# A change to a kernel

A Trainium2 kernel in Tile for eight cores. Each change is traced through the code before it is run; then its result is given, and at the end why.

## The inputs

From the reference program:

~~~python
D_MODEL = 1024
BATCH = 1
SEQ = 4096
DEPTH = 1
MEM_LEN = 256
EPS = 1e-6
LRU_WIDTH = D_MODEL
LRU_HEADS = 8
LRU_HEAD_DIM = LRU_WIDTH // LRU_HEADS
CONV_WIDTH = 4
LRU_C = 8.0
GLA_HEADS = 4
GLA_DV = D_MODEL // 8
GLA_DK = GLA_DV // 2
GLA_V_WIDTH = GLA_HEADS * GLA_DV
GLA_K_WIDTH = GLA_HEADS * GLA_DK
GLA_RANK = 16
GLA_TAU = 16.0
GLA_CHUNK = 64
XA_HEADS = 4
XA_HEAD_DIM = D_MODEL // 8
XA_WIDTH = XA_HEADS * XA_HEAD_DIM
MIX_WIDTH = LRU_WIDTH + GLA_V_WIDTH + XA_WIDTH
IN_SIZES = (LRU_WIDTH, GLA_K_WIDTH, GLA_K_WIDTH, GLA_V_WIDTH, GLA_RANK, XA_WIDTH, MIX_WIDTH)
IN_WIDTH = LRU_WIDTH + 2 * GLA_K_WIDTH + GLA_V_WIDTH + GLA_RANK + XA_WIDTH + MIX_WIDTH
kernel_name = "hybrid_rglru_gla_memxattn_parallel_heads"
_first_inputs = setup_float32
_narrow_inputs = setup_float32
~~~

The reference program's inputs, by name, type and shape, before any split over the cores:

~~~text
x: bfloat16 [1, 4096, 1024]
mem: bfloat16 [1, 256, 1024]
norm_g: bfloat16 [1, 1024]
mem_norm_g: bfloat16 [1, 1024]
w_in: bfloat16 [1, 1024, 4624]
conv_w: bfloat16 [1, 4, 1024]
conv_b: bfloat16 [1, 1024]
lru_w_a: bfloat16 [1, 8, 128, 128]
lru_b_a: bfloat16 [1, 8, 128]
lru_w_i: bfloat16 [1, 8, 128, 128]
lru_b_i: bfloat16 [1, 8, 128]
lru_lambda: bfloat16 [1, 1024]
gla_w_g2: bfloat16 [1, 16, 256]
gla_b_g: bfloat16 [1, 256]
gla_norm_g: bfloat16 [1, 512]
w_mem_kv: bfloat16 [1, 1024, 1024]
w_out: bfloat16 [1, 2048, 1024]
final_norm_g: bfloat16 [1024]
~~~

## The kernel

This version passes the check below. Lines that stand in the diff are not repeated here, as marked.

~~~python
import contextlib
import numpy as np
import concourse.bass as bass
from concourse import mybir
from concourse.libnrt import PhysicalAddress, get_dma_mask_from_physical, logical_to_physical_core_id
ACT = mybir.ActivationFunctionType
ALU = mybir.AluOpType
AX = mybir.AxisListType
F32 = mybir.dt.float32
F32R = mybir.dt.float32r
BF16 = mybir.dt.bfloat16
F16 = mybir.dt.float16
U8 = mybir.dt.uint8
ALL = ("core_a", "core_b", "hbm")
GROUPS = [list(range(8))]
T = 512
NB = 4
EPS = 1e-6
def input_shard_spec():
    return {"x": (None, ALL, None), "w_mem_kv": (None, None, ALL)}
def _tables():
    import ml_dtypes
    ident = np.eye(128, dtype=np.float32)
    j = np.arange(128)[:, None]
    i = np.arange(128)[None, :]
    cm = np.tile((j <= i).astype(np.uint8)[:, None, :], (1, 4, 1)).reshape(128, 512)
    sm = np.ones((128, 512), np.float32)
    sm[:, ::128] = 0.0
    rk = np.zeros((8, 128, 88), np.float32)
    for p in range(8):
        rk[p, :, p] = 1.0
        if p > 0:
            rk[p, :, 8 + p - 1] = 1.0
        rk[p, :, 16:24] = (np.arange(8) < p)
        for r in range(8):
            for r2 in range(8):
                rk[p, :, 24 + r * 8 + r2] = 1.0 if r < r2 < p else 0.0
    return ident.astype(ml_dtypes.bfloat16), ident.astype(np.float16), cm, sm, rk
def kernel(tc, ins, outs):
    nc = tc.nc
    es = contextlib.ExitStack()
    with es:
        E = mybir.EngineType
# ... lines 44 to 62 stand in the diff
    ps = es.enter_context(tc.psum_pool(name="ps", bufs=1))
    wpool = es.enter_context(tc.sbuf_pool(name="wp", bufs=5))
    wk = es.enter_context(tc.sbuf_pool(name="wk", bufs=2))
    lru_cm = tc.sbuf_pool(name="lru", bufs=1)
    lru = lru_cm.__enter__()
    early_cm = tc.sbuf_pool(name="early", bufs=1)
    early = early_cm.__enter__()
    def pt(shape, dt, tag, name):
        return ps.tile(shape, dt, tag=tag, bufs=4, name=name)
    xs = wpool.tile([128, NB, 1024], BF16, tag="w", name="xs")
    xv = ins["x"][0].rearrange("(b p) d -> p b d", p=128)
    for b in range(NB):
        nc.sync.dma_start(out=xs[:, b, :], in_=xv[:, b, :])
    eps_t = cst.tile([128, 1], F32, name="eps_t")
    nc.vector.memset(eps_t[:], EPS)
    warm = cst.tile([128, 1], F32, name="warm")
    nc.scalar.activation(warm[:], eps_t[:], ACT.Sqrt)
    identh = cst.tile([128, 128], F16, name="identh")
    nc.scalar.dma_start(out=identh[:], in_=identh_d[:])
    ngr = cst.tile([16, 128], BF16, name="ngr")
    nc.scalar.dma_start(out=ngr[0:8, :], in_=ins["norm_g"][:].rearrange("o (k p) -> (o k) p", p=128))
    nc.scalar.dma_start(out=ngr[8:16, :], in_=ins["mem_norm_g"][:].rearrange("o (k p) -> (o k) p", p=128))
    ident = cst.tile([128, 128], BF16, name="ident")
    nc.scalar.dma_start(out=ident[:], in_=ident_d[:])
    win = ins["w_in"][0].rearrange("(k p) n -> p k n", p=128)
    def load_w(c0, n, parts=1):
        t = wpool.tile([128, 8, n], BF16, tag="w", name=f"w{c0}")
        s = n // parts
        for i in range(parts):
            nc.sync.dma_start(out=t[:, :, i * s:(i + 1) * s], in_=win[:, :, c0 + i * s:c0 + (i + 1) * s])
        return t
    wu = [load_w(0, 512, 2)]
    memx = wpool.tile([128, 2, 1024], BF16, tag="w", name="memx")
    nc.sync.dma_start(out=memx[:], in_=ins["mem"][0].rearrange("(b p) d -> p b d", p=128))
    wkv = cst.tile([128, 8, 128], BF16, name="wkv")
    nc.sync.dma_start(out=wkv[:], in_=ins["w_mem_kv"][0].rearrange("(k p) n -> p k n", p=128))
    wu.append(load_w(512, 512))
    prow = cst.tile([128, 128], BF16, name="prow")
    nc.gpsimd.memset(prow[:], 0.0)
    PO = {}
    r0 = 0
    def prm(name, ap, n):
        nonlocal r0
        nc.gpsimd.dma_start(out=prow[r0:r0 + n, :], in_=ap)
        PO[name] = r0
        r0 += n
    prm("cb", ins["conv_b"][:].rearrange("o (k p) -> (o k) p", p=128), 8)
    prm("cw", ins["conv_w"][0].rearrange("w (k p) -> (w k) p", p=128), 32)
    prm("ba", ins["lru_b_a"][0], 8)
    prm("bi", ins["lru_b_i"][0], 8)
    prm("lam", ins["lru_lambda"][:].rearrange("o (k p) -> (o k) p", p=128), 8)
    prm("bg", ins["gla_b_g"][:].rearrange("o (k p) -> (o k) p", p=128), 2)
    prm("gn", ins["gla_norm_g"][:].rearrange("o (k p) -> (o k) p", p=128), 4)
    wa = cst.tile([128, 8, 128], BF16, name="wa")
    wi = cst.tile([128, 8, 128], BF16, name="wi")
    nc.gpsimd.dma_start(out=wa[:], in_=ins["lru_w_a"][0].rearrange("h i j -> i h j"))
    nc.gpsimd.dma_start(out=wi[:], in_=ins["lru_w_i"][0].rearrange("h i j -> i h j"))
    wg2 = cst.tile([16, 256], BF16, name="wg2")
    nc.gpsimd.dma_start(out=wg2[:], in_=ins["gla_w_g2"][0])
    wgl = cst.tile([128, 8, 16], BF16, name="wgl")
    nc.gpsimd.dma_start(out=wgl[:], in_=win[:, :, 2048:2064])
    sm = cst.tile([128, 512], F32, name="sm")
    nc.gpsimd.dma_start(out=sm[:], in_=sm_d[:])
    pid = nc.gpsimd.partition_id()
    rk = cst.tile([128, 88], F32, name="rk")
    nc.gpsimd.dma_start(out=rk[:], in_=rk_d[bass.ds(pid, 1), :, :].rearrange("o p f -> (o p) f"))
    cm = cst.tile([128, 512], U8, name="cm")
    nc.sync.dma_start(out=cm[:], in_=cm_d[:])
    wqk = load_w(1024, 512)
    wv = load_w(1536, 512)
    wgx = load_w(2064, 512)
    fng = cst.tile([128, 1024], BF16, name="fng")
    nc.sync.dma_start(out=fng[:], in_=ins["final_norm_g"][:].partition_broadcast(128))
    ones = cst.tile([128, 1], BF16, name="ones")
    nc.vector.memset(ones[:], 1.0)
    mhalf = cst.tile([128, 16], F32, name="mhalf")
    nc.vector.memset(mhalf[:], -0.5)
    kdz = cst.tile([128, 4, T], BF16, name="kdz")
    nc.gpsimd.memset(kdz[:], 0.0)
    att = cst.tile([128, 4, T], BF16, name="att")
    nc.gpsimd.memset(att[:], 0.0)
    sz = cst.tile([128, 4, 2, 128], BF16, name="sz")
    gam = cst.tile([128, 16], F32, name="gam")
    def rstd_of(ss, n):
        rs = wk.tile([128, 1], F32, tag="rs", bufs=4, name="rs")
        nc.scalar.activation(rs[:], ss, ACT.Sqrt, bias=eps_t[:], scale=1.0 / n)
        rr = wk.tile([128, 1], F32, tag="rr", bufs=8, name="rr")
        nc.vector.reciprocal(rr[:], rs[:])
        return rr
    def sumsq(src):
        junk = early.tile([128, 1024], BF16, tag="junk", bufs=1, name="junk")
        ss = wk.tile([128, 1], F32, tag="ss", bufs=4, name="ss")
# ... lines 155 to 161 stand in the diff
        tp = pt([128, 8, 128], F16, "aux", "tp")
        for k in range(8):
            nc.tensor.transpose(tp[:, k, :], h[:, k * 128:(k + 1) * 128], identh[:])
        return tp
    def g_evac(tp, g0, dst):
        g = gam[:, g0:g0 + 8].unsqueeze(2).to_broadcast([128, 8, 128])
# ... lines 168 to 176 stand in the diff
        for k in range(8):
            nc.tensor.matmul(pu[m][:, sl], lhsT=wu[0][:, k, m * 128:(m + 1) * 128], rhs=hT[:, k, sl],
                             start=(k == 0), stop=(k == 7))
    srcs = [(xs[:, b, :], 0, hT[:, :, b * 128:(b + 1) * 128]) for b in range(NB)]
    srcs += [(memx[:, b, :], 8, mT[:, :, b * 128:(b + 1) * 128]) for b in range(2)]
    tps = {}
    for b in range(7):
        if b < 6:
            h = scaled(srcs[b][0], sumsq(srcs[b][0]))
            tps[b] = h_T(h)
        if b == 3:
            u_half(0, 0)
            u_half(1, 0)
# ... lines 190 to 195 stand in the diff
    nc.tensor.transpose(pp[:], prow[:], ident[:])
    par = cst.tile([128, 128], F32, name="par")
    nc.vector.tensor_copy(par[:], pp[:])
    hb = cst.tile([128, 16], F32, name="hb")
    nc.vector.tensor_scalar(hb[:], par[:, PO["ba"]:PO["ba"] + 16], 0.5, None, ALU.mult)
    nbg = cst.tile([128, 2], F32, name="nbg")
    nc.vector.tensor_scalar(nbg[:], par[:, PO["bg"]:PO["bg"] + 2], -1.0, None, ALU.mult)
# ... lines 203 to 212 stand in the diff
    def proj(w, off, n=128):
        p = pt([n, T], F32, "mm", "pmm")
        for k in range(8):
            nc.tensor.matmul(p[:], lhsT=w[:, k, off:off + n], rhs=hT[:, k, :], start=(k == 0), stop=(k == 7))
        return p
    uT = lru.tile([128, 8, 3 + T], BF16, name="uT")
    mlt = uT[:, :, 3:]
    uc = lru.tile([128, 8, T], BF16, tag="uc", name="uc")
    aa = lru.tile([128, 8, T], F32, name="aa")
    bx = lru.tile([128, 8, T], BF16, name="bx")
    sumr = cst.tile([128, 8], F32, name="sumr")
    hs = cst.tile([128, 24], BF16, name="hs")
    tcv = {}
    def uevac(m, p):
        nc.scalar.copy(uT[:, m, 3:], p[:])
        nc.gpsimd.tensor_copy(hs[:, 3 * m:3 * m + 3], uT[:, m, T:T + 3])
        w0 = PO["cw"] + m
        t = lru.tile([128, T], BF16, tag="tcv", bufs=3, name="tcv")
        nc.gpsimd.tensor_scalar(t[:, 3:], uT[:, m, 3:T], par[:, w0:w0 + 1], col("cb", m), ALU.mult, ALU.add)
        tcv[m] = t
    def conv(*ms):
        for kk in range(1, 4):
            for m in ms:
                w0 = PO["cw"] + m
                dst = uc[:, m, 3:] if kk == 3 else tcv[m][:, 3:]
                nc.vector.scalar_tensor_tensor(dst, uT[:, m, 3 + kk:kk + T], par[:, w0 + 8 * kk:w0 + 8 * kk + 1], tcv[m][:, 3:], ALU.mult, ALU.add)
    def gates(m):
        pr = pt([128, T], F32, "aux", "pr")
        nc.tensor.matmul(pr[:, 3:], lhsT=wa[:, m, :], rhs=uc[:, m, 3:], start=True, stop=True)
        pi = pt([128, T], F32, "aux", "pi")
        nc.tensor.matmul(pi[:, 3:], lhsT=wi[:, m, :], rhs=uc[:, m, 3:], start=True, stop=True)
        return pr, pi
# ... lines 245 to 262 stand in the diff
    kvs = cst.tile([128, 256], F32R, name="kvs")
    nc.scalar.copy(kvs[:], kvp[:])
    kva = cst.tile([128, 8, 256], F32R, name="kva")
    G = {}
    for m in range(4, 8):
        p = proj(wu[1], (m - 4) * 128)
        uevac(m, p)
        G[m - 4] = gates(m - 4)
        if m >= 5:
            tanhs(m - 5, G[m - 5])
        if m % 2:
            conv(m - 1, m)
    with tc.collective(replica_groups=GROUPS, shared_outs=[kva[:]], sems=1) as cc:
        inc = cc.remote_dma_broadcast_einops(kva[:], kvs[:], remote_sem=cc.sems[0], repeat="R p f -> S p R f")
        cc.wait_inc(cc.sems[0], inc, acquire=[kva[:]])
    hr = cst.tile([128, 8, 24], BF16, name="hr")
# ... lines 279 to 351 stand in the diff
    halo = wk.tile([128, 24], F32, tag="halo", bufs=1, name="halo")
    nc.vector.tensor_reduce(halo[:], hsel[:], AX.X, ALU.add)
    nc.vector.tensor_copy(uT[:, :, 0:3], halo[:].rearrange("p (m c) -> p m c", c=3))
    ct = wk.tile([128, 2, 8, 3], F32, tag="ct", bufs=1, name="ct")
    def wcol(name, k=0, n=8):
        return par[:, PO[name] + k:PO[name] + k + n].unsqueeze(2).to_broadcast([128, n, 3])
    for kk in range(4):
        nc.vector.tensor_tensor(ct[:, 1], uT[:, :, kk:kk + 3], wcol("cw", 8 * kk), ALU.mult)
        nc.vector.tensor_tensor(ct[:, 0] if kk < 3 else uc[:, :, 0:3], ct[:, 1], wcol("cb") if kk == 0 else ct[:, 0], ALU.add)
    ph = pt([128, 2, 8, 3], F32, "aux", "ph")
    for m in range(8):
        nc.tensor.matmul(ph[:, 0, m, :], lhsT=wa[:, m, :], rhs=uc[:, m, 0:3], start=True, stop=True)
# ... lines 364 to 371 stand in the diff
    sr3 = wk.tile([128, 8], F32, tag="sr3", bufs=1, name="sr3")
    nc.vector.tensor_reduce(sr3[:], ct[:, 0], AX.X, ALU.add)
    nc.vector.tensor_tensor(sumr[:], sumr[:], sr3[:], ALU.add)
    apre = wk.tile([128, 8], F32, tag="apre", bufs=1, name="apre")
    nc.vector.tensor_tensor(apre[:], sumr[:], cc1[:], ALU.mult)
    nc.vector.tensor_tensor(apre[:], apre[:], ccT[:], ALU.add)
    nc.scalar.activation(ae[:, :, 0], apre[:], ACT.Exp)
    nc.vector.scalar_tensor_tensor(ct[:, 0], ct[:, 0], 1.0, cc1[:].unsqueeze(2).to_broadcast([128, 8, 3]), ALU.add, ALU.mult)
    nc.scalar.activation(aa[:, :, 0:3], ct[:, 0], ACT.Exp)
    nc.scalar.activation(ct[:, 1], ct[:, 0], ACT.Exp, scale=2.0)
    nc.vector.tensor_scalar(mlt[:, :, 0:3], ct[:, 1], -0.25, 0.25, ALU.mult, ALU.add)
    nc.vector.scalar_tensor_tensor(bx[:, :, 0:3], bx[:, :, 0:3], 1.0, uc[:, :, 0:3], ALU.add, ALU.mult)
    early_cm.__exit__(None, None, None)
    qx = cst.tile([128, 4, T], F32R, name="qx")
    def qx_tile(h):
        p = proj(wgx, h * 128)
        nc.scalar.copy(qx[:, h, :], p[:])
    krT = cst.tile([128, 2, 4, 128], BF16, name="krT")
    for t in range(2):
        tp = pt([128, 4, 128], F32, "aux", "ktp")
        for c in range(4):
            for hh in range(2):
                nc.tensor.matmul(tp[:, c, :], lhsT=kdz[:, 2 * t + hh, c * 128:(c + 1) * 128], rhs=ident[:], start=(hh == 0), stop=(hh == 1))
        nc.scalar.copy(krT[:, t], tp[:])
    kv = cst.tile([128, 4, 2, 128], BF16, name="kv")
    qx_tile(0)
    for c in range(4):
        pk = pt([128, 2, 256], F32, "aux", "pk")
        for t in range(2):
            nc.tensor.matmul(pk[:, t, :], lhsT=krT[:, t, c, :], rhs=vs[:, c, t * 256:(t + 1) * 256], start=True, stop=True)
        for hh in range(2):
            sl = slice(64 * hh, 64 * hh + 64)
            nc.vector.tensor_tensor(kv[sl, c], pk[sl, :, hh * 128:(hh + 1) * 128],
                                    sdec[sl, 1, :, c:c + 1].to_broadcast([64, 2, 128]), ALU.mult)
    st = cst.tile([128, 2, 128], F32, name="st")
    for c in range(1, 4):
        for t in range(2):
            nc.vector.scalar_tensor_tensor(st[:, t, :], kv[:, 0, t, :] if c == 1 else st[:, t, :], sdec[:, 2, t, c:c + 1], kv[:, c, t, :], ALU.mult, ALU.add)
    gs = cst.tile([128, 130], F32, name="gs")
    nc.vector.tensor_copy(gs[:, 0:128].bitcast(BF16), st[:].rearrange("p t v -> p (t v)"))
    nc.vector.tensor_copy(gs[:, 128:130], ld[:])
    gr = cst.tile([128, 8, 130], F32, name="gr")
    with tc.collective(replica_groups=GROUPS, shared_outs=[gr[:]], sems=1) as cc:
# ... lines 415 to 426 stand in the diff
    wg = {i: load_w(2576 + 512 * i, 512) for i in (2, 0, 1, 3)}
    def gproj(m):
# ... lines 429 to 452 stand in the diff
    for t in range(2):
        nc.vector.tensor_tensor(wl[:, t], rk[:, 24:88].rearrange("p (r s) -> p r s", s=8),
# ... lines 455 to 461 stand in the diff
        for t in range(2):
            g = gr[:, r, t * 64:(t + 1) * 64].bitcast(BF16)
            if r == 0:
                nc.vector.tensor_scalar(s_in[:, t, :], g, wr[:, t, 0:1], None, ALU.mult)
            else:
# ... lines 467 to 478 stand in the diff
        for c in range(4):
            cs = slice(c * 128, c * 128 + 128)
            nc.tensor.matmul(po[:, cs], lhsT=sz[hl, c, h // 2, :], rhs=qd[hl, h // 2, cs], start=(c == 0), stop=False)
        for c in range(4):
            cs = slice(c * 128, c * 128 + 128)
# ... lines 484 to 550 stand in the diff
                nc.tensor.matmul(pscr[:, i, :], lhsT=qx[:, 2 * hp + i, b * 128:(b + 1) * 128], rhs=kva[:, 2 * hp + i, :], start=True, stop=True)
# ... lines 552 to 558 stand in the diff
            rsm = wk.tile([128, 2], F32, tag="rsm", bufs=4, name="rsm")
            nc.vector.reciprocal(rsm[:], sums[:])
            for i in range(2):
# ... lines 562 to 573 stand in the diff
        pxo = pt([128, 4, 128], F32, "aux", "pxo")
        for h in range(4):
            for mb in range(2):
                nc.tensor.matmul(pxo[:, h, :], lhsT=vmm[:, mb, h, :], rhs=pT[:, h, mb, :], start=(mb == 0), stop=(mb == 1))
        bs = slice(b * 128, b * 128 + 128)
        nc.vector.tensor_tensor(sg[:, 12:16, bs], pxo[:], sg[:, 12:16, bs], ALU.mult)
    def op_mm(p, b, n, k0, k1):
        bs = slice(b * 128, b * 128 + 128)
# ... lines 582 to 621 stand in the diff
~~~

## The check

Each version is built for the chip and then run in the instruction-level simulator with its race detector on. The run must end, and the outputs must be finite and agree with the reference within bounds. A version can fail by a data race, a semaphore race, a deadlock, NaN or inf, wrong values, a read of memory that it has not written, or a refusal by the build. The simulator fills memory that was never written with NaN and refuses most reads of bytes that still belong to an earlier tile. Tile gives a tile its slot at its first write; tiles of one tag take their slots in the order in which the code first writes them, while other ready work may be reordered; a deadlock over slots is found when the kernel is built. The race detector takes semaphore waits and drains, with what follows from them, as order. Queue order serves between TensorE's matmuls and transposes, except in the row-tile case below; on another engine it does not order a compute instruction's write after an earlier compute instruction's read, whatever the distance. It also counts as data races, when nothing orders them, two engines on one PSUM bank and 32-partition quadrant, reads included; two matmuls from different row tiles of one tiling mode into one bank and quadrant; and two Pool instructions in which different Q7 cores both read or both write the same 16 partitions, the cores being counted from each operand's start partition. A wait on an engine's compute instruction covers its earlier compute instructions. Most reads of SBUF or PSUM bytes last written under another tensor's name are refused, padding included.

## Change 1, to the kernel above

~~~diff
--- before.py
+++ after.py
@@ -44,19 +44,18 @@
         es.enter_context(tc.manual_schedule(engines={E.PE, E.Activation, E.DVE}))
         _body(tc, nc, es, ins, outs[0])
 def _to_rank0(tc, cc, rec, src):
-    total = 0
-    masks = {}
     for arm in tc.SwitchCoreId([mybir.EngineType.Pool], n=128):
         rank = arm.logical % 8
-        dst = logical_to_physical_core_id(arm.logical - rank, arm.node_id_4, trn_type="TRN2")
-        mask = get_dma_mask_from_physical(int(arm) % 128, dst)
-        pa = PhysicalAddress.from_phys(dst)
-        masks[int(arm)] = mask
-        cc.remote_dma(rec[:, rank, :], src[:], remote_sem=cc.sems[0], pid=pa.pnc, routing_id=pa.rid, dma_engine_mask=mask)
+        group = [logical_to_physical_core_id(arm.logical - rank + r, arm.node_id_4, trn_type="TRN2") for r in range(8)]
+        mask = get_dma_mask_from_physical(group[rank], group[0])
+        pa = PhysicalAddress.from_phys(group[0])
+        for n in range(2):
+            cc.remote_dma(rec[:, rank, n * 512:(n + 1) * 512], src[:, n], remote_sem=cc.sems[n],
+                          pid=pa.pnc, routing_id=pa.rid, dma_engine_mask=mask)
         if rank == 0:
-            group = [logical_to_physical_core_id(arm.logical + r, arm.node_id_4, trn_type="TRN2") for r in range(8)]
-            n = sum(bin(get_dma_mask_from_physical(g, dst)).count("1") for g in group)
-            cc.wait_inc(cc.sems[0], n, acquire=[rec[:]])
+            inc = sum(bin(get_dma_mask_from_physical(g, group[0])).count("1") for g in group)
+            for n in range(2):
+                cc.wait_inc(cc.sems[n], inc, acquire=[rec[:, :, n * 512:(n + 1) * 512]])
 def _body(tc, nc, es, ins, out):
     ident_d, identh_d, cm_d, sm_d, rk_d = [nc.inline_tensor(a, name=f"tab{i}") for i, a in enumerate(_tables())]
     cst = es.enter_context(tc.sbuf_pool(name="cst", bufs=1))
@@ -155,7 +154,7 @@
         nc.scalar.activation(junk[:], src, ACT.Square, accum_out=ss[:])
         return rstd_of(ss[:], 1024)
     def scaled(src, rr):
-        h = early.tile([128, 1024], F16, tag="h", bufs=3, name="h")
+        h = early.tile([128, 1024], F16, tag="h", bufs=2, name="h")
         nc.vector.tensor_scalar(h[:], src, rr[:], None, ALU.mult)
         return h
     def h_T(h):
@@ -168,9 +167,7 @@
         nc.vector.tensor_tensor(dst, tp[:], g, ALU.mult)
     hT = cst.tile([128, 8, T], F16, name="hT")
     mT = early.tile([128, 8, 256], F16, name="mT")
-    pn = pt([128, 16], BF16, "aux", "pn")
-    nc.tensor.transpose(pn[:], ngr[:], ident[0:16, 0:16])
-    nc.vector.tensor_copy(gam[:], pn[:])
+    glr = cst.tile([16, T], BF16, name="glr")
     pu = [pt([128, T], F32, "mm", "pu") for _ in range(4)]
     def u_half(m, half):
         sl = slice(256 * half, 256 * half + 256)
@@ -190,6 +187,15 @@
         if b == 4:
             u_half(2, 0)
             u_half(3, 0)
+        if b == 1:
+            pn = pt([128, 16], BF16, "aux", "pn")
+            nc.tensor.transpose(pn[:], ngr[:], ident[0:16, 0:16])
+            nc.vector.tensor_copy(gam[:], pn[:])
+        if b == 5:
+            pg = pt([16, T], F32, "aux", "pg")
+            for k in range(8):
+                nc.tensor.matmul(pg[:], lhsT=wgl[:, k, :], rhs=hT[:, k, :], start=(k == 0), stop=(k == 7))
+            nc.scalar.copy(glr[:], pg[:])
         if b > 0:
             g_evac(tps[b - 1], srcs[b - 1][1], srcs[b - 1][2])
     pp = pt([128, 128], BF16, "aux", "pp")
@@ -203,10 +209,8 @@
     splam = cst.tile([128, 8], F32, name="splam")
     nc.scalar.activation(splam[:], par[:, PO["lam"]:PO["lam"] + 8], ACT.Softplus, scale=-1.0)
     cc1 = cst.tile([128, 8], F32, name="cc1")
-    cc2 = cst.tile([128, 8], F32, name="cc2")
     ccT = cst.tile([128, 8], F32, name="ccT")
     nc.vector.tensor_scalar(cc1[:], splam[:], -4.0, None, ALU.mult)
-    nc.vector.tensor_scalar(cc2[:], splam[:], -8.0, None, ALU.mult)
     nc.vector.tensor_scalar(ccT[:], splam[:], -4.0 * T, None, ALU.mult)
     def col(name, k=0):
         return par[:, PO[name] + k:PO[name] + k + 1]
@@ -245,18 +249,26 @@
     def tanhs(m, g):
         nc.scalar.activation(aa[:, m, 3:], g[0][:, 3:], ACT.Tanh, bias=hb[:, m:m + 1], scale=0.5, accum_out=sumr[:, m:m + 1])
         nc.scalar.activation(bx[:, m, 3:], g[1][:, 3:], ACT.Tanh, bias=hb[:, 8 + m:9 + m], scale=0.5)
-        nc.gpsimd.tensor_scalar(bx[:, m, 3:], bx[:, m, 3:], 1.0, None, ALU.add)
-        nc.gpsimd.tensor_tensor(bx[:, m, 3:], bx[:, m, 3:], uc[:, m, 3:], ALU.mult)
+    def bx0(m):
+        nc.vector.scalar_tensor_tensor(bx[:, m, 3:], bx[:, m, 3:], 1.0, uc[:, m, 3:], ALU.add, ALU.mult)
     def exps(m):
         a2 = lru.tile([128, T], F32, tag="a2", bufs=2, name="a2")
-        nc.scalar.activation(a2[:, 3:], aa[:, m, 3:], ACT.Exp, bias=cc2[:, m:m + 1], scale=cc2[:, m:m + 1])
         nc.scalar.activation(aa[:, m, 3:], aa[:, m, 3:], ACT.Exp, bias=cc1[:, m:m + 1], scale=cc1[:, m:m + 1])
+        nc.gpsimd.tensor_tensor(a2[:, 3:], aa[:, m, 3:], aa[:, m, 3:], ALU.mult)
         nc.gpsimd.tensor_scalar(mlt[:, m, 3:], a2[:, 3:], -0.25, 0.25, ALU.mult, ALU.add)
+    spl = lru.tile([128, 2, T], F32, tag="spl", name="spl")
     for m in range(4):
         u_half(m, 1)
+        if m == 0:
+            for t in range(2):
+                pl = pt([128, T], F32, "aux", "pl")
+                nc.tensor.matmul(pl[:], lhsT=wg2[:, t * 128:(t + 1) * 128], rhs=glr[:], start=True, stop=True)
+                nc.scalar.activation(spl[:, t, :], pl[:], ACT.Softplus, bias=nbg[:, t:t + 1], scale=-1.0)
         uevac(m, pu[m])
         if m % 2:
             conv(m - 1, m)
+    cum = cst.tile([128, 2, T], F32, name="cum")
+    nc.vector.tensor_tensor_scan(cum[:, 0, :], sm[:], spl[:, 0, :], 0.0, ALU.mult, ALU.add)
     kvp = pt([128, 256], F32, "aux", "kvp")
     for k in range(8):
         nc.tensor.matmul(kvp[:], lhsT=wkv[:, k, :], rhs=mT[:, k, :], start=(k == 0), stop=(k == 7))
@@ -279,73 +291,58 @@
     with tc.collective(replica_groups=GROUPS, shared_outs=[hr[:]], sems=1) as cc:
         inc = cc.remote_dma_broadcast_einops(hr[:], hs[:], remote_sem=cc.sems[0], repeat="R p f -> S p R f")
         cc.wait_inc(cc.sems[0], inc, acquire=[hr[:]])
-    spl = lru.tile([128, 2, T], F32, tag="spl", name="spl")
+    nc.vector.tensor_tensor_scan(cum[:, 1, :], sm[:], spl[:, 1, :], 0.0, ALU.mult, ALU.add)
     qs = lru.tile([128, 2, T], BF16, tag="qs", name="qs")
     ks = lru.tile([128, 2, T], BF16, tag="ks", name="ks")
     vs = cst.tile([128, 4, 512], BF16, name="vs")
-    glr = cst.tile([16, T], BF16, name="glr")
-    pg = proj(wgl, 0, 16)
-    tanhs(3, G[3])
-    nc.scalar.copy(glr[:], pg[:])
-    G[4] = gates(4)
-    exps(0)
-    pq0 = proj(wqk, 0)
-    tanhs(4, G[4])
-    pls = []
-    for t in range(2):
-        pl = pt([128, T], F32, "aux", "pl")
-        nc.tensor.matmul(pl[:], lhsT=wg2[:, t * 128:(t + 1) * 128], rhs=glr[:], start=True, stop=True)
-        pls.append(pl)
-    for t in range(2):
-        nc.scalar.activation(spl[:, t, :], pls[t][:], ACT.Softplus, bias=nbg[:, t:t + 1], scale=-1.0)
-    nc.scalar.activation(qs[:, 0, :], pq0[:], ACT.Copy, scale=0.125)
-    for i in range(5, 8):
-        G[i] = gates(i)
-        p = proj(wqk, 128 * (i - 4))
-        tanhs(i, G[i])
-        if i == 5:
-            nc.scalar.activation(qs[:, 1, :], p[:], ACT.Copy, scale=0.125)
-        else:
-            nc.scalar.copy(ks[:, i - 6, :], p[:])
-        exps(i - 4)
-    cum = cst.tile([128, 2, T], F32, name="cum")
-    for t in range(2):
-        nc.vector.tensor_tensor_scan(cum[:, t, :], sm[:], spl[:, t, :], 0.0, ALU.mult, ALU.add)
     c4 = cum[:].rearrange("p t (c i) -> p t c i", i=128)
     dm = spl
     sdec = cst.tile([128, 3, 2, 4], F32, name="sdec")
     dml = wk.tile([128, 2, 4], F32, tag="dml", bufs=1, name="dml")
-    nc.vector.tensor_tensor(dml[:], c4[:, :, :, 63], c4[:, :, :, 127], ALU.subtract)
+    eq = lru.tile([128, 2, T], BF16, tag="eq", name="eq")
+    ek = lru.tile([128, 2, T], BF16, tag="ek", name="ek")
     ld = cst.tile([128, 2], F32, name="ld")
-    nc.vector.tensor_reduce(ld[:], c4[:, :, :, 127], AX.X, ALU.add)
-    for t in range(2):
-        nc.vector.tensor_tensor(dm[:, t, :].rearrange("p (c i) -> p c i", i=128), c4[:, t],
-                                c4[:, t, :, 63:64].to_broadcast([128, 4, 128]), ALU.subtract)
+    qd = cst.tile([128, 2, T], BF16, name="qd")
+    for i in range(4):
+        if i == 0:
+            tanhs(3, G[3])
+        p = proj(wqk, 128 * i)
+        G[4 + i] = gates(4 + i)
+        if i < 2:
+            nc.vector.tensor_scalar(qs[:, i, :], p[:], 0.125, None, ALU.mult)
+        else:
+            nc.vector.tensor_copy(ks[:, i - 2, :], p[:])
+        tanhs(4 + i, G[4 + i])
+        exps(i)
+        if i == 0:
+            nc.vector.tensor_tensor(dml[:], c4[:, :, :, 63], c4[:, :, :, 127], ALU.subtract)
+            nc.vector.tensor_reduce(ld[:], c4[:, :, :, 127], AX.X, ALU.add)
+            for t in range(2):
+                nc.vector.tensor_tensor(dm[:, t, :].rearrange("p (c i) -> p c i", i=128), c4[:, t],
+                                        c4[:, t, :, 63:64].to_broadcast([128, 4, 128]), ALU.subtract)
+        if i == 1:
+            nc.scalar.activation(sdec[:, 0], c4[:, :, :, 63], ACT.Exp, scale=-1.0 / 16)
+            nc.scalar.activation(sdec[:, 1], dml[:], ACT.Exp, scale=1.0 / 16)
+            nc.scalar.activation(sdec[:, 2], c4[:, :, :, 127], ACT.Exp, scale=-1.0 / 16)
+        if i == 2:
+            nc.scalar.activation(ek[:], dm[:], ACT.Exp, scale=1.0 / 16)
+            nc.scalar.activation(eq[:], dm[:], ACT.Exp, scale=-1.0 / 16)
     def pv_tile(c):
         p = pt([128, T], F32, "mm", "pv")
         for k in range(8):
             nc.tensor.matmul(p[:], lhsT=hT[:, k, c * 128:(c + 1) * 128], rhs=wv[:, k, :], start=(k == 0), stop=(k == 7))
-        nc.scalar.copy(vs[:, c, :], p[:])
-    pv_tile(0)
-    nc.scalar.activation(sdec[:, 0], c4[:, :, :, 63], ACT.Exp, scale=-1.0 / 16)
-    nc.scalar.activation(sdec[:, 1], dml[:], ACT.Exp, scale=1.0 / 16)
-    nc.scalar.activation(sdec[:, 2], c4[:, :, :, 127], ACT.Exp, scale=-1.0 / 16)
-    eq = lru.tile([128, 2, T], BF16, name="eq")
-    ek = lru.tile([128, 2, T], BF16, name="ek")
-    nc.scalar.activation(ek[:], dm[:], ACT.Exp, scale=1.0 / 16)
-    exps(4)
-    pv_tile(1)
-    nc.scalar.activation(eq[:], dm[:], ACT.Exp, scale=-1.0 / 16)
-    exps(5)
-    qd = cst.tile([128, 2, T], BF16, name="qd")
+        nc.vector.tensor_copy(vs[:, c, :], p[:])
     for t in range(2):
         for hh in range(2):
             sl = slice(64 * hh, 64 * hh + 64)
             nc.vector.tensor_tensor(kdz[sl, 2 * t + hh, :], ks[sl, t, :], ek[sl, t, :], ALU.mult)
     for t in range(2):
         nc.vector.tensor_tensor(qd[:, t, :], qs[:, t, :], eq[:, t, :], ALU.mult)
-    pv_tile(2)
-    exps(6)
+    for c in range(4):
+        pv_tile(c)
+        exps(4 + c)
+        bx0(2 * c)
+        bx0(2 * c + 1)
     hsel = wk.tile([128, 24, 8], F32, tag="hsel", bufs=1, name="hsel")
     nc.vector.tensor_tensor(hsel[:], hr[:].rearrange("p r f -> p f r"),
                             rk[:, 8:16].unsqueeze(1).to_broadcast([128, 24, 8]), ALU.mult)
@@ -364,8 +361,6 @@
         nc.tensor.matmul(ph[:, 1, m, :], lhsT=wi[:, m, :], rhs=uc[:, m, 0:3], start=True, stop=True)
     nc.vector.scalar_tensor_tensor(ct[:].rearrange("p a m c -> p (a m) c"), ph[:].rearrange("p a m c -> p (a m) c"), 0.5,
                                    hb[:].unsqueeze(2).to_broadcast([128, 16, 3]), ALU.mult, ALU.add)
-    pv_tile(3)
-    exps(7)
     nc.scalar.activation(ct[:, 0], ct[:, 0], ACT.Tanh)
     nc.scalar.activation(bx[:, :, 0:3], ct[:, 1], ACT.Tanh)
     ae = cst.tile([128, 8, 2], F32, name="ae")
@@ -415,12 +410,6 @@
         inc = cc.remote_dma_broadcast_einops(gr[:], gs[:], remote_sem=cc.sems[0], repeat="R p f -> S p R f")
         cc.wait_inc(cc.sems[0], inc, acquire=[gr[:]])
     qx_tile(1)
-    for h in range(4):
-        pa = pt([128, T], F32, "aux", "pa")
-        for c in range(4):
-            cs = slice(c * 128, c * 128 + 128)
-            nc.tensor.matmul(pa[:, cs], lhsT=kdz[:, h, cs], rhs=qd[:, h // 2, cs], start=True, stop=True)
-        nc.vector.copy_predicated(att[:, h, :], cm[:], pa[:])
     qx_tile(2)
     qx_tile(3)
     sg = cst.tile([128, 16, T], BF16, name="sg")
@@ -429,24 +418,17 @@
         return proj(wg[m // 4], (m % 4) * 128)
     def silu(m, p):
         nc.scalar.activation(sg[:, m, :], p[:], ACT.Silu)
-    gp = {}
-    for m in (8, 9, 10, 11):
-        gp[m] = gproj(m)
     for m in range(8):
         nc.scalar.activation(mlt[:, m, :], mlt[:, m, :], ACT.Sqrt)
         nc.vector.tensor_tensor(bx[:, m, :], bx[:, m, :], mlt[:, m, :], ALU.mult)
         hj = lru.tile([128, T], F32, tag="hj", bufs=1, name="hj")
         nc.vector.tensor_tensor_scan(hj[:], aa[:, m, :], bx[:, m, :], 0.0, ALU.mult, ALU.add)
-        nc.vector.tensor_copy(ae[:, m, 1:2], hj[:, T - 1:T])
-    for m in (8, 9, 10, 11):
-        silu(m, gp[m])
+        nc.gpsimd.tensor_copy(ae[:, m, 1:2], hj[:, T - 1:T])
     ar = cst.tile([128, 9, 16], F32, name="ar")
     nc.gpsimd.memset(ar[:, 0, :], 0.0)
     with tc.collective(replica_groups=GROUPS, shared_outs=[ar[:, 1:9, :]], sems=1) as cc:
         inc = cc.remote_dma_broadcast_einops(ar[:, 1:9, :], ae[:].rearrange("p m e -> p (m e)"), remote_sem=cc.sems[0], repeat="R p f -> S p R f")
         cc.wait_inc(cc.sems[0], inc, acquire=[ar[:, 1:9, :]])
-    for m in range(0, 4):
-        silu(m, gproj(m))
     ldr = wk.tile([128, 2, 8], F32, tag="ldr", bufs=1, name="ldr")
     nc.vector.tensor_copy(ldr[:].rearrange("p t r -> p r t"), gr[:, :, 128:130])
     wl = wk.tile([128, 2, 8, 8], F32, tag="wl", bufs=1, name="wl")
@@ -455,7 +437,15 @@
                                 ldr[:, t, :].unsqueeze(1).to_broadcast([128, 8, 8]), ALU.mult)
     wr = wk.tile([128, 2, 8], F32, tag="wr", bufs=1, name="wr")
     nc.vector.tensor_reduce(wr[:], wl[:], AX.X, ALU.add)
+    for m in (8, 9, 10, 11, 0, 1):
+        silu(m, gproj(m))
     nc.scalar.activation(wr[:], wr[:], ACT.Exp, scale=-1.0 / 16)
+    for h in range(4):
+        pa = pt([128, T], F32, "aux", "pa")
+        for c in range(4):
+            cs = slice(c * 128, c * 128 + 128)
+            nc.tensor.matmul(pa[:, cs], lhsT=kdz[:, h, cs], rhs=qd[:, h // 2, cs], start=True, stop=True)
+        nc.vector.copy_predicated(att[:, h, :], cm[:], pa[:])
     nc.vector.tensor_tensor(wr[:], wr[:], rk[:, 16:24].unsqueeze(1).to_broadcast([128, 2, 8]), ALU.mult)
     s_in = wk.tile([128, 2, 128], F32, tag="s_in", bufs=1, name="s_in")
     for r in range(7):
@@ -467,12 +457,32 @@
                 nc.vector.scalar_tensor_tensor(s_in[:, t, :], g, wr[:, t, r:r + 1], s_in[:, t, :], ALU.mult, ALU.add)
     for c in range(4):
         for t in range(2):
-            nc.gpsimd.tensor_scalar(sz[:, c, t, :], s_in[:, t, :], sdec[:, 0, t, c:c + 1], None, ALU.mult)
+            nc.scalar.activation(sz[:, c, t, :], s_in[:, t, :], ACT.Copy, scale=sdec[:, 0, t, c:c + 1])
             if c < 3:
                 nc.vector.scalar_tensor_tensor(s_in[:, t, :], s_in[:, t, :], sdec[:, 2, t, c:c + 1], kv[:, c, t, :], ALU.mult, ALU.add)
+    for m in (2, 3, 4, 5):
+        silu(m, gproj(m))
+    arv = ar[:, 0:8, :].rearrange("p r (m e) -> p m r e", e=2)
+    sA = wk.tile([128, 8, 8], F32, tag="sA", bufs=1, name="sA")
+    sE = wk.tile([128, 8, 8], F32, tag="sE", bufs=1, name="sE")
+    nc.vector.tensor_copy(sA[:], arv[:, :, :, 0])
+    nc.vector.tensor_copy(sE[:], arv[:, :, :, 1])
+    sH = wk.tile([128, 8, 8], F32, tag="sH", bufs=1, name="sH")
+    nc.vector.tensor_tensor_scan(sH[:].rearrange("p m r -> p (m r)"), sA[:].rearrange("p m r -> p (m r)"),
+                                 sE[:].rearrange("p m r -> p (m r)"), 0.0, ALU.mult, ALU.add)
+    nc.vector.tensor_tensor(sH[:], sH[:], rk[:, 0:8].unsqueeze(1).to_broadcast([128, 8, 8]), ALU.mult)
+    h0 = cst.tile([128, 8], F32, name="h0")
+    nc.vector.tensor_reduce(h0[:], sH[:], AX.X, ALU.add)
+    def rescan(m):
+        hh_ = lru.tile([128, T], BF16, tag="hh", bufs=2, name="hh_")
+        nc.vector.tensor_tensor_scan(hh_[:], aa[:, m, :], bx[:, m, :], h0[:, m:m + 1], ALU.mult, ALU.add)
+        nc.vector.tensor_tensor(sg[:, m, :], hh_[:], sg[:, m, :], ALU.mult)
     osb = lru.tile([128, 4, T], BF16, tag="spl", name="osb")
     osq = lru.tile([128, 8, T], BF16, tag="uc", name="osq")
     pss = pt([128, 4, 4], F32, "aux", "pss")
+    def pss_mm(h):
+        for c in range(4):
+            nc.tensor.matmul(pss[:, h, c:c + 1], lhsT=osq[:, h, c * 128:(c + 1) * 128], rhs=ones[:], start=True, stop=True)
     for h in range(4):
         po = pt([128, T], F32, "aux", "po")
         hl = slice(64 * (h % 2), 64 * (h % 2) + 64)
@@ -484,67 +494,47 @@
             nc.tensor.matmul(po[:, cs], lhsT=vs[:, c, h * 128:(h + 1) * 128], rhs=att[:, h, cs], start=False, stop=(c == 3))
         nc.scalar.activation(osq[:, h], po[:], ACT.Square, scale=128 ** -0.5)
         nc.vector.scalar_tensor_tensor(osb[:, h], po[:], col("gn", h), sg[:, 8 + h, :], ALU.mult, ALU.mult)
-        p = gproj(4 + h)
-        for c in range(4):
-            nc.tensor.matmul(pss[:, h, c:c + 1], lhsT=osq[:, h, c * 128:(c + 1) * 128], rhs=ones[:], start=True, stop=True)
-        silu(4 + h, p)
+        rescan(h)
+        if h == 1:
+            silu(6, gproj(6))
+            pss_mm(0)
+            pss_mm(1)
+    silu(7, gproj(7))
+    pss_mm(2)
+    pss_mm(3)
+    vb = lru.tile([128, 4, 256], BF16, tag="qs", name="vb")
+    nc.gpsimd.tensor_copy(vb[:], kva[:, 4:8, :])
     ms = wk.tile([128, 16], F32, tag="ms", bufs=1, name="ms")
     nc.vector.tensor_scalar(ms[:], pss[:].rearrange("p h c -> p (h c)"), EPS, None, ALU.add)
     rst = wk.tile([128, 16], F32, tag="rst", bufs=1, name="rst")
     nc.gpsimd.tensor_tensor(rst[:], ms[:], mhalf[:], ALU.pow)
     rsb = wk.tile([128, 16], BF16, tag="rsb", bufs=1, name="rsb")
     nc.gpsimd.tensor_copy(rsb[:], rst[:])
-    def gla_norm(h):
+    rescan(4)
+    silu(12, gproj(12))
+    silu(13, gproj(13))
+    for h in range(4):
         pb = pt([128, T], F32, "aux", "pb")
         for c in range(4):
             nc.tensor.matmul(pb[:, c * 128:(c + 1) * 128], lhsT=rsb[:, 4 * h + c:4 * h + c + 1].to_broadcast([128, 128]), rhs=ident[:], start=True, stop=True)
         nc.vector.tensor_tensor(sg[:, 8 + h, :], osb[:, h], pb[:], ALU.mult)
-    for m in range(12, 14):
-        p = gproj(m)
-        for h in (2 * (m - 12), 2 * (m - 12) + 1):
-            gla_norm(h)
-        silu(m, p)
-    arv = ar[:, 0:8, :].rearrange("p r (m e) -> p m r e", e=2)
-    sA = wk.tile([128, 8, 8], F32, tag="sA", bufs=1, name="sA")
-    sE = wk.tile([128, 8, 8], F32, tag="sE", bufs=1, name="sE")
-    nc.vector.tensor_copy(sA[:], arv[:, :, :, 0])
-    nc.vector.tensor_copy(sE[:], arv[:, :, :, 1])
-    sH = wk.tile([128, 8, 8], F32, tag="sH", bufs=1, name="sH")
-    nc.vector.tensor_tensor_scan(sH[:].rearrange("p m r -> p (m r)"), sA[:].rearrange("p m r -> p (m r)"),
-                                 sE[:].rearrange("p m r -> p (m r)"), 0.0, ALU.mult, ALU.add)
-    nc.vector.tensor_tensor(sH[:], sH[:], rk[:, 0:8].unsqueeze(1).to_broadcast([128, 8, 8]), ALU.mult)
-    h0 = cst.tile([128, 8], F32, name="h0")
-    nc.vector.tensor_reduce(h0[:], sH[:], AX.X, ALU.add)
-    for m in range(8):
-        hh_ = lru.tile([128, T], BF16, tag="hh", bufs=2, name="hh_")
-        nc.vector.tensor_tensor_scan(hh_[:], aa[:, m, :], bx[:, m, :], h0[:, m:m + 1], ALU.mult, ALU.add)
-        nc.vector.tensor_tensor(sg[:, m, :], hh_[:], sg[:, m, :], ALU.mult)
-    for m in range(14, 16):
-        silu(m, gproj(m))
-    lru_cm.__exit__(None, None, None)
-    late = es.enter_context(tc.sbuf_pool(name="late", bufs=1, reuse_waits="tile"))
+    rescan(5)
+    vmm = cst.tile([128, 2, 4, 128], BF16, name="vmm")
+    pvt = pt([128, 2, 4, 128], BF16, "aux", "pvt")
+    for h in range(4):
+        for mb in range(2):
+            nc.tensor.transpose(pvt[:, mb, h, :], vb[:, h, mb * 128:(mb + 1) * 128], ident[:])
+    nc.scalar.copy(vmm[:], pvt[:])
     wo = []
     wov = ins["w_out"][0].rearrange("(k p) n -> p k n", p=128)
     for i in range(4):
         w = wpool.tile([128, 4, 1024], BF16, tag="w", name=f"wo{i}")
         nc.sync.dma_start(out=w[:], in_=wov[:, 4 * i:4 * i + 4, :])
         wo.append(w)
-    xr = late.tile([128, NB, 1024], BF16, name="xr")
-    nc.sync.dma_start(out=xr[:], in_=xv)
-    recs = [late.tile([128, 8, 1024], BF16, tag="rec", bufs=2, name="rec") for _ in range(2)]
-    for r in recs:
-        nc.gpsimd.memset(r[:], 0.0)
-    vb = late.tile([128, 4, 256], BF16, name="vb")
-    nc.scalar.copy(vb[:], kva[:, 4:8, :])
-    vmm = late.tile([128, 2, 4, 128], BF16, name="vmm")
-    pvt = pt([128, 2, 4, 128], BF16, "aux", "pvt")
-    for h in range(4):
-        for mb in range(2):
-            nc.tensor.transpose(pvt[:, mb, h, :], vb[:, h, mb * 128:(mb + 1) * 128], ident[:])
-    nc.scalar.copy(vmm[:], pvt[:])
     sc = 128 ** -0.5
     def xa_scores(b):
         pes = []
+        pe4 = late.tile([128, 2, 2, 256], BF16, tag="pe", bufs=2, name="pe4") if b else lru.tile([128, 2, 2, 256], BF16, tag="eq", name="pe4")
         for hp in range(2):
             pscr = pt([128, 2, 256], F32, "aux", "pscr")
             for i in range(2):
@@ -552,7 +542,7 @@
             nm = wk.tile([128, 2], F32, tag="nm", bufs=4, name="nm")
             nc.vector.tensor_reduce(nm[:], pscr[:], AX.X, ALU.max)
             nc.vector.tensor_scalar(nm[:], nm[:], -sc, None, ALU.mult)
-            pe = late.tile([128, 2, 256], BF16, tag="pe", bufs=4, name="pe")
+            pe = pe4[:, hp]
             sums = wk.tile([128, 2], F32, tag="sums", bufs=4, name="sums")
             for i in range(2):
                 nc.scalar.activation(pe[:, i, :], pscr[:, i, :], ACT.Exp, bias=nm[:, i:i + 1], scale=sc, accum_out=sums[:, i:i + 1])
@@ -562,12 +552,12 @@
                 nc.vector.tensor_scalar(pe[:, i, :], pe[:, i, :], rsm[:, i:i + 1], None, ALU.mult)
             pes.append(pe)
         return pes
-    def xa_T(pes):
+    def xa_T(pes, b):
         ptT = pt([128, 4, 2, 128], BF16, "aux", "ptT")
         for h in range(4):
             for mb in range(2):
                 nc.tensor.transpose(ptT[:, h, mb, :], pes[h // 2][:, h % 2, mb * 128:(mb + 1) * 128], ident[:])
-        pT = late.tile([128, 4, 2, 128], BF16, tag="pT", bufs=2, name="pT")
+        pT = late.tile([128, 4, 2, 128], BF16, tag="pT", bufs=2, name="pT") if b else lru.tile([128, 4, 2, 128], BF16, tag="ek", name="pT")
         nc.scalar.copy(pT[:], ptT[:])
         return pT
     def xa_pv(b, pT):
@@ -582,40 +572,52 @@
         for k in range(k0, k1):
             nc.tensor.matmul(p[:], lhsT=sg[:, k, bs], rhs=wo[k // 4][:, k % 4, n * 512:(n + 1) * 512], start=(k == 0), stop=(k == 15))
     pes = xa_scores(0)
+    rescan(6)
+    silu(14, gproj(14))
+    pT = xa_T(pes, 0)
+    silu(15, gproj(15))
+    xa_pv(0, pT)
+    rescan(7)
+    lru_cm.__exit__(None, None, None)
+    late = es.enter_context(tc.sbuf_pool(name="late", bufs=1, reuse_waits="tile"))
+    xr = late.tile([128, NB, 1024], BF16, name="xr")
+    nc.sync.dma_start(out=xr[:], in_=xv)
+    ov = out[0].rearrange("(r b p) d -> b p r d", r=8, p=128)
     for b in range(NB):
         z = late.tile([128, 1024], F32, tag="z", bufs=2, name="z")
+        zf = late.tile([128, 1024], F32, tag="zf", bufs=2, name="zf")
+        zo = late.tile([128, 2, 512], BF16, tag="zo", bufs=2, name="zo")
+        rec = late.tile([128, 8, 1024], BF16, tag="rec", bufs=2, name="rec")
         sz2 = wk.tile([128, 2], F32, tag="sz2", bufs=2, name="sz2")
         pz = [pt([128, T], F32, "mm", "pz") for _ in range(2)]
-        if b == 0:
-            op_mm(pz[0], b, 0, 0, 8)
-            pT = xa_T(pes)
-            op_mm(pz[1], b, 1, 0, 8)
-            xa_pv(0, pT)
-            op_mm(pz[0], b, 0, 8, 16)
-            op_mm(pz[1], b, 1, 8, 12)
-            pes = xa_scores(1)
-            op_mm(pz[1], b, 1, 12, 16)
-        else:
-            op_mm(pz[0], b, 0, 0, 8)
-            if b < NB - 1:
-                pes = xa_scores(b + 1)
-            op_mm(pz[0], b, 0, 8, 16)
-            op_mm(pz[1], b, 1, 0, 16)
+        more = b < NB - 1
         for n in range(2):
-            nc.vector.tensor_tensor(z[:, n * 512:(n + 1) * 512], pz[n][:], xr[:, b, n * 512:(n + 1) * 512], ALU.add)
+            ns = slice(n * 512, (n + 1) * 512)
+            if n == 0:
+                op_mm(pz[0], b, 0, 0, 6)
+                if more:
+                    pes = xa_scores(b + 1)
+                op_mm(pz[0], b, 0, 6, 16)
+            else:
+                op_mm(pz[1], b, 1, 0, 6)
+                if more:
+                    pT = xa_T(pes, b + 1)
+                op_mm(pz[1], b, 1, 6, 16)
+                if more:
+                    xa_pv(b + 1, pT)
+            nc.vector.tensor_tensor(z[:, ns], pz[n][:], xr[:, b, ns], ALU.add)
             jk = late.tile([128, 512], BF16, tag="jk", bufs=2, name="jk")
-            nc.scalar.activation(jk[:], z[:, n * 512:(n + 1) * 512], ACT.Square, scale=1.0 / 32, accum_out=sz2[:, n:n + 1])
-        if b < NB - 1:
-            pT = xa_T(pes)
-            xa_pv(b + 1, pT)
+            nc.scalar.activation(jk[:], z[:, ns], ACT.Square, scale=1.0 / 32, accum_out=sz2[:, n:n + 1])
+            nc.vector.tensor_tensor(zf[:, ns], z[:, ns], fng[:, ns], ALU.mult)
         ssz = wk.tile([128, 1], F32, tag="ssz", bufs=2, name="ssz")
         nc.vector.tensor_scalar(ssz[:], sz2[:, 0:1], sz2[:, 1:2], EPS, ALU.add, ALU.add)
         rr = wk.tile([128, 1], F32, tag="rr", bufs=8, name="rr")
         nc.gpsimd.tensor_tensor(rr[:], ssz[:], mhalf[:, 0:1], ALU.pow)
-        zo = late.tile([128, 1024], BF16, tag="zo", bufs=2, name="zo")
-        nc.vector.scalar_tensor_tensor(zo[:], z[:], rr[:], fng[:], ALU.mult, ALU.mult)
-        rec = recs[b % 2]
-        with tc.collective(replica_groups=GROUPS, shared_outs=[rec[:]], sems=1, alternate_barrier_sems=True) as cc:
+        nc.vector.tensor_scalar(zo[:, 0], zf[:, 0:512], rr[:], None, ALU.mult)
+        nc.scalar.activation(zo[:, 1], zf[:, 512:1024], ACT.Copy, scale=rr[:])
+        with tc.collective(replica_groups=GROUPS, shared_outs=[rec[:]], sems=2, alternate_barrier_sems=True) as cc:
             _to_rank0(tc, cc, rec, zo)
-        ov = out[0].rearrange("(r b p) d -> b p r d", r=8, p=128)
-        nc.sync.dma_start(out=ov[b], in_=rec[:])
+        for arm in tc.SwitchCoreId([mybir.EngineType.SP], n=128):
+            if arm.logical % 8 == 0:
+                for n in range(2):
+                    nc.sync.dma_start(out=ov[b][:, :, n * 512:(n + 1) * 512], in_=rec[:, :, n * 512:(n + 1) * 512])
~~~

### Trace

1. Hunks, in order.
 - `_to_rank0`: one remote DMA becomes two, on `cc.sems[0]` and `cc.sems[1]`, column halves of `rec`.
 - `h`: 3 slots to 2.
 - `pn`/`gam` move to b==1; `glr` and `pg` move to b==5.
 - `cc2` goes; `a2` becomes `aa*aa` on Pool; `bx0` moves to DVE.
 - `spl`, `pl` and the scans move earlier.
 - The q/k loop is rewritten; q, k and v are evacuated on DVE.
 - `pv_tile(3)`/`exps(7)` move ahead of the halo work.
 - `pa` and the silu order move; `sz` goes to ACT.
 - Rescans are interleaved; `pss_mm` is split.
 - `vb` takes tag "qs"; `vmm` goes to `cst`; block 0's `pe4`/`pT` take tags "eq"/"ek".
 - Tail: `zf`, `zo` as [128,2,512], `rec` without memset, output DMA only where `arm.logical % 8 == 0`.

2. `gam` at b=1: is it written before its first read? `tensor_copy(gam[:], pn[:])` stands before `g_evac(tps[0], ...)` in the same trip, and trip 0 has no `g_evac`. Aux slots at b=1: tps[0], tps[1], pn, three of four. Written first.

3. `pg` at b=5 reads `hT[:, k, :]`, all 512 columns. Blocks 0 to 3 are evacuated in trips 1, 2, 3 and 4. Aux then holds tps[4], tps[5] and pg. `u_half` at b=3 reads blocks 0 and 1, evacuated in trips 1 and 2. With two `h` slots, `scaled` in trip b needs the transposes of h(b-2), which PE issued two trips earlier and which wait on nothing later. No cycle.

4. `pl` at m=0 reads `glr`, copied at b=5, and `nbg`, computed just after `par`. `spl` comes before both scans. `dm = spl` is overwritten at i==0, after the scan of `cum[:, 1, :]` in the DVE's manual order; Tile adds the waits.

5. q/k loop, PSUM. On entry G[3] holds two aux slots; G[2]'s were released by `tanhs(2)`. Trip 0: `tanhs(3)` frees two, `gates(4)` takes two. Trip 1: `gates(5)` takes G[3]'s; trip 3: `gates(7)` takes G[5]'s. `p` uses one "mm" slot per trip. DVE evacuating a PSUM bank into bf16 SBUF is legal. `ek`/`eq` are written at i==2, after `dm` from i==0; `kdz` reads `ks` only after i==3.

6. Can `exps` damage `uT`? `mlt = uT[:, :, 3:]`, so `mlt[:, m, 3:]` is `uT` column 6 onward. The halo convolution reads columns 0 to 5 (kk=3 reads 3:6). They are disjoint, so moving `exps(7)` ahead is safe. `bx0` covers m = 0,1 then 2,3 up to 6,7, once each on columns 3 onward; columns 0:3 keep their own operation. The removed Pool pair did the same arithmetic. `exp(cc1(t+1))` squared is `exp(2cc1(t+1))`, and `cc2` was 2·cc1, so values hold. The Pool operands all start at partition 0.

7. `sz` on ACT uses `ACT.Copy` with a `[P,1]` scale; the Trainium skill's ScalarE page allows a pointer scale and lists a plain copy on that engine. `s_in` is read by ACT before DVE overwrites it, and Tile tracks that pair.

8. `po`/`pss`. PE order: po0, po1, gproj6, pss_mm(0), pss_mm(1), po2, po3, gproj7, pss_mm(2), pss_mm(3). `pss` takes its slot at its first write, after po1; po0's and po1's readers wait on nothing later. `pss_mm(0)` needs osq0, queued on ACT before `silu(6)`. Each column is a complete one-matmul group. `rescan(0)` to `rescan(5)` follow silu 0 to 5; 6 and 7 follow `silu(6)` and `silu(7)`. `h0` is reduced before this loop.

9. Reused tags. `vb`: 4·256·2 = 2048 B, equal to `qs`; `pe4` is 2048 in "eq"; `pT` is 2048 in "ek". Each former owner's last reader (`qd`, `kdz`) is long past. `vb` on Pool reads SBUF only. For b=0 the conditional expressions choose `lru`, so `late` is not evaluated early. `xa_T(pes, 0)`, `xa_pv(0, pT)` and `rescan(7)` precede `lru_cm.__exit__`.

10. Weight slots: `wo0` to `wo3` are loaded while `wg[3]` is still needed by gproj 14 and 15. Five slots: wgx, wg2, wg0, wg1, wg3. The first four have had their last use (qx, gproj 8–11, 0–3, 4–7), so four `wo` tiles fit beside wg3. No slot deadlock.

11. Space. `h` gives back 2048 B, `vmm` costs 2048 B and `cc2` gives 32 B, so the phase with `lru` and `early` is not larger. `late`: xr 8192, rec 32768, z 8192, zf 8192, zo 4096, jk 2048, pe 4096, pT 4096, in all 71680 B. `lru`: uT 8240, uc 8192, aa 16384, bx 8192, tcv 3072, a2 4096, spl 4096, qs/ks/eq/ek 8192, hj 2048, hh 2048, in all 64560; `early` is 10240; sum 74800. `late` fits beneath that.

12. Tail loop. b=0 uses the prepared `sg[:, 12:16]`; trip b prepares b+1 between pieces of the `pz` groups, in other banks, so the accumulation survives. `xa_pv(b+1)` comes after the `op_mm` of block b and touches other columns. b=3 skips the preparation. `zo[:, 0]` is written by DVE and `zo[:, 1]` by ACT before the collective.

13. Semaphores: each core sends one DMA per sem, and rank 0 waits for the sum of the eight masks on each. No two halves share a count, so neither wait can be met by the other half.

14. `rec` without memset: does anything read unwritten bytes? On rank 0, eight ranks × two halves cover [128,8,1024], and both waits acquire their halves. Other ranks no longer read it, since the SP DMA stands under `arm.logical % 8 == 0`. The first-write wait the memset carried now rests on `shared_outs=[rec[:]]`, the form `kva` and `gr` use without memset. Reuse at b=2 must follow the b=0 DMA; that rests on the collective's entry handshake and on Tile's handling of an SP switch with empty arms, neither printed. Non-zero ranks formerly wrote zeros to `out`, so a comparison of their copies with the reference would already have failed; leaving them unwritten should not matter.

15. Weighing: no fault follows from the printed lines. The riskiest new access is rank 0's output DMA from the never-memset `rec`, closed by `cc.wait_inc(cc.sems[n], inc, acquire=...)` on both halves together with the rank test. The forecast is a pass, with the remaining doubt on the SP switch and the unwritten outputs of other ranks.

Verdict before the run: it passes the check (chance of passing: 77 in 100).

### Result

The version passed the check.

## Why change 1 passed

A near version read memory that it had not written, or went out of bounds:

~~~text
concourse.bass_interp.WorkerFailure: Worker process crashed during simulation: 5 (exit code 1), 8 (exit code 1)
Worker 5 raised RuntimeError: Attempt to read data for sbuf tensor rec_1343 (id: 174) accessed memory that's potentially conflicting with
- aa_364 (line 225, id: 75)
- bx_365 (line 226, id: 76)
- osb_1088 (line 480, id: 143)
~~~

From that version to this one:

~~~diff
--- before.py
+++ after.py
@@ -618,4 +618,6 @@
         with tc.collective(replica_groups=GROUPS, shared_outs=[rec[:]], sems=2, alternate_barrier_sems=True) as cc:
             _to_rank0(tc, cc, rec, zo)
-        for n in range(2):
-            nc.sync.dma_start(out=ov[b][:, :, n * 512:(n + 1) * 512], in_=rec[:, :, n * 512:(n + 1) * 512])
+        for arm in tc.SwitchCoreId([mybir.EngineType.SP], n=128):
+            if arm.logical % 8 == 0:
+                for n in range(2):
+                    nc.sync.dma_start(out=ov[b][:, :, n * 512:(n + 1) * 512], in_=rec[:, :, n * 512:(n + 1) * 512])
~~~

The easiest place to break was `rec` on ranks other than 0. `_to_rank0` addresses every `cc.remote_dma` to `group[0]`, so only rank 0 ever receives `rec`. The kernel before cleared both buffers with `nc.gpsimd.memset(r[:], 0.0)`, so there the unconditional `nc.sync.dma_start(out=ov[b], in_=rec[:])` read zeros on the other seven ranks. The change drops that memset.

In the near version the output DMAs still ran on every core. Workers 5 and 8 crashed; the printed error is worker 5's, a read of `rec_1343`, whose bytes still belonged to `aa_364`, `bx_365` and `osb_1088`, tiles of the `lru` pool that `late` replaces. The message gives no ranks, but the repair leaves rank 0's reads in place and passes, so the refused reads were on other ranks. The two versions differ only in the SP switch with `if arm.logical % 8 == 0:`, which keeps the read where data arrives.

On rank 0, eight ranks send both column halves. Here `cc.wait_inc` executes nothing itself; it makes later accesses to the `acquire=` slices wait for each announced count, and a read after the Pool switch waits for the largest count over its arms.

The deciding rule, that most reads of bytes still held by an earlier tile are refused, comes from the check's description and the simulator's message. On a chip those reads would likely have sent stale bytes to `out` (not run).

The trace in hindsight. Step 14 decided it: it tied the removed memset to the new rank test and found that the other ranks no longer read `rec`. Step 13 covers rank 0's arrival; the reading there is made to wait by the acquired slices, since `cc.wait_inc` holds no engine here.

Two parts of step 14 were guesses: that `shared_outs=[rec[:]]` takes over the first-write wait, and the handshake ordering the reuse of `rec` at b=2. The pass shows that both orders hold in the simulator, though not which mechanism gives them, and it settles the SP switch and the unwritten outputs of other ranks. The space totals recount: 64560 and 10240 make 74800, and `late` is 71680.

To carry over. When a change drops the memset of a buffer that only one rank receives into, check that every read of it on the other ranks is removed or guarded by the same rank test.
